# A change to a kernel

A Trainium2 kernel in raw Bass. Each change is traced through the code before it is run; then its result is given, and at the end why.

## The inputs

From the reference program:

~~~python
D_MODEL = 1024
BATCH = 1
SEQ = 1024
DEPTH = 2
N_META = 16
CHUNK = 64
META_PAD = CHUNK - N_META
D_MIX = D_MODEL
LRU_WIDTH = D_MIX // 2
LRU_HEADS = 8
LRU_HEAD_DIM = LRU_WIDTH // LRU_HEADS
LRU_C = 8.0
CONV_WIDTH = 4
CONV_LEFT = 2
CONV_RIGHT = CONV_WIDTH - 1 - CONV_LEFT
GLA_WIDTH = D_MIX - LRU_WIDTH
GLA_HEADS = 4
GLA_DV = GLA_WIDTH // GLA_HEADS
GLA_DK = GLA_DV // 2
GLA_RANK = 16
GLA_GATE_NORM = 16.0
D_FF = 4 * D_MODEL
EPS = 1e-6
IN_WIDTHS = [LRU_WIDTH, LRU_WIDTH,
             GLA_HEADS * GLA_DK, GLA_HEADS * GLA_DK,
             GLA_WIDTH, GLA_WIDTH,
             GLA_RANK, GLA_RANK]
D_IN = int(sum(IN_WIDTHS))
IN_SPLITS = [int(s) for s in np.cumsum(IN_WIDTHS)[:-1]]
kernel_name = "bidir_hymba_rglru_gla_block"
_drawn_inputs = setup_inputs
def setup_inputs(seed: int = 0) -> dict:
    key = jax.random.key(seed)
    ks = iter(jax.random.split(key, 40))
    nrm = lambda shape, scale: jax.random.normal(next(ks), shape, jnp.float32) * scale
    gain = lambda shape: 1.0 + nrm(shape, 0.05)
    def lam(shape):
        u = jax.random.uniform(next(ks), shape, jnp.float32, 0.9, 0.999)
        s = u ** (1.0 / LRU_C)
        return jnp.log(s) - jnp.log1p(-s)
    L = DEPTH
    return {
        "x": nrm((BATCH, SEQ, D_MODEL), 1.0),
        "meta_tokens": nrm((N_META, D_MODEL), 1.0),
        "norm_mix_pre": gain((L, D_MODEL)),
        "norm_mix_post": gain((L, D_MODEL)),
        "norm_mlp_pre": gain((L, D_MODEL)),
        "norm_mlp_post": gain((L, D_MODEL)),
        "w_in": nrm((L, D_MODEL, D_IN), D_MODEL ** -0.5),
        "conv_w": nrm((L, CONV_WIDTH, LRU_WIDTH), CONV_WIDTH ** -0.5),
        "conv_b": nrm((L, LRU_WIDTH), 0.01),
        "lru_wa_f": nrm((L, LRU_HEADS, LRU_HEAD_DIM, LRU_HEAD_DIM), LRU_HEAD_DIM ** -0.5),
        "lru_ba_f": nrm((L, LRU_WIDTH), 0.01),
        "lru_wx_f": nrm((L, LRU_HEADS, LRU_HEAD_DIM, LRU_HEAD_DIM), LRU_HEAD_DIM ** -0.5),
        "lru_bx_f": nrm((L, LRU_WIDTH), 0.01),
        "lru_lambda_f": lam((L, LRU_WIDTH)),
        "lru_wa_b": nrm((L, LRU_HEADS, LRU_HEAD_DIM, LRU_HEAD_DIM), LRU_HEAD_DIM ** -0.5),
        "lru_ba_b": nrm((L, LRU_WIDTH), 0.01),
        "lru_wx_b": nrm((L, LRU_HEADS, LRU_HEAD_DIM, LRU_HEAD_DIM), LRU_HEAD_DIM ** -0.5),
        "lru_bx_b": nrm((L, LRU_WIDTH), 0.01),
        "lru_lambda_b": lam((L, LRU_WIDTH)),
        "gla_wg_f": nrm((L, GLA_RANK, GLA_HEADS * GLA_DK), GLA_RANK ** -0.5),
        "gla_bg_f": nrm((L, GLA_HEADS * GLA_DK), 0.1),
        "gla_wg_b": nrm((L, GLA_RANK, GLA_HEADS * GLA_DK), GLA_RANK ** -0.5),
        "gla_bg_b": nrm((L, GLA_HEADS * GLA_DK), 0.1),
        "gla_head_norm": gain((L, GLA_WIDTH)),
        "w_out": nrm((L, D_MIX, D_MODEL), D_MIX ** -0.5),
        "w_mlp_up": nrm((L, D_MODEL, D_FF), D_MODEL ** -0.5),
        "w_mlp_down": nrm((L, D_FF, D_MODEL), D_FF ** -0.5),
    }
def setup_inputs(seed=0):
    import zlib
    import numpy as np
    out = dict(_drawn_inputs(seed))
    spreads = {}
    factors = {'lru_ba_f': 51.006,
     'lru_bx_f': 34.426,
     'lru_ba_b': 47.313,
     'lru_bx_b': 31.446,
     'gla_bg_f': 3.101,
     'gla_bg_b': 3.131}
    for name, (base, spread) in spreads.items():
        noise = np.random.default_rng([zlib.crc32(name.encode()), seed]).standard_normal(out[name].shape)
        drawn = base * np.exp(spread * noise) if base else spread * noise
        out[name] = __import__('jax').numpy.asarray(drawn.astype(out[name].dtype))
    for name, factor in factors.items():
        out[name] = (out[name] * factor).astype(out[name].dtype)
    return out
~~~

## The kernel

This version passes the check below. Parts that the changes do not touch are left out, as marked.

~~~python
import concourse.bass as bass
from concourse import mybir
from contextlib import ExitStack
from dataclasses import dataclass
L = 2
D = 1024
N_META, SEQ = 16, 1024
NT = N_META + SEQ
NB, BN = 3, 348
NP = NB * BN
KT = D // 128
LW, LT = 512, 4
DK, DV, HEADS, RANK = 64, 128, 4, 16
C, NC = 104, NT // 104
MID = C // 2 - 1
F_TILES, GROUPS, GT = 32, 8, 4
# ... lines 17 to 20 left out
UNITS = U_MLP + 8 * GROUPS
PAIRS = UNITS // 2
# ... lines 23 to 33 left out
J_O, J_MLP = 44, 52
NJ = J_MLP + 12 * GROUPS
SET_JOBS = ((NJ + 1) // 2, NJ // 2)
MIDDLE = GROUPS - 2
SKIPPED = 8 * MIDDLE
COUNTED_UNITS, COUNTED_PAIRS, COUNTED_TILES = UNITS - SKIPPED, PAIRS - SKIPPED // 2, F_TILES - GT * MIDDLE
PRODUCTS, OPERANDS, WEIGHT_SUMS = 7, 14, 8
(UP_A11, UP_S1, UP_S2, UP_S4, UP_S3, UP_A12, UP_A22,
 DN_S4, DN_S3, DN_A11, DN_S1, DN_S2, DN_A12, DN_A22) = range(OPERANDS)
# ... lines 43 to 57 left out
def j_down(g, m): return J_MLP + 12 * g + GT + m
PRE_MIX, POST_MIX, PRE_MLP, POST_MLP, NEXT_PRE_MIX = range(5)
LATE = ((2, 4), (3, KT))
BANKS = 2 * NB
NX, QT = NB * KT // 2, KT // 2
SQ_RING = 3
FIRST = 3
X_PER = LT + HEADS + 2 * NX
# ... lines 66 to 99 left out
def total(per_phase, l, phase):
    return sum(per_phase(i // 2, i % 2) for i in range(2 * l + phase))
def whole(l, phase): return KT - LATE[l][phase]
def whole_adds(l, phase): return max(whole(l, phase) - 1, 0)
def per_block(l, phase): return LATE[l][phase] - (whole(l, phase) == 0)
def adds(l, phase): return whole_adds(l, phase) + projected_tokens(l, phase).nb * per_block(l, phase)
# ... lines 106 to 153 left out
def trunk_kernel(nc, x_in, w_units, w_zg, w_gates, w_decay, params, h_out):
# ... lines 155 to 160 left out
    with ctx:
# ... lines 162 to 166 left out
        w_raw = sb("w_raw", [128, 2, 8, 128])
# ... lines 168 to 235 left out
        wslots = (w_hl[:, 0], w_hl[:, 1], w_third, w_fourth, *w_out)
# ... lines 237 to 286 left out
        w_loaded = [sem(f"w_loaded{i}") for i in range(2)]
        w_rounded = sem("w_rounded")
        w_ready = sem("w_ready")
# ... lines 290 to 294 left out
        x_loaded = [sem(f"x_loaded{n}") for n in range(NX)]
        mm_done = sem("mm_done")
        ps_free = [sem("ps_free_a"), sem("ps_free_b")]
        x_hi, x_lo = sem("x_hi"), sem("x_lo")
# ... lines 299 to 318 left out
        sq_y, acc_done = sem("sq_y"), sem("acc_done")
# ... lines 320 to 341 left out
        def done(l, j):
            return l * NJ + j + 1
# ... lines 344 to 347 left out
        def _(sp):
            sp.sem_inc(w_ready, 2)
            for s in (mm_done, *ps_free, ylru_done, lru_h, a_lo):
# ... lines 351 to 357 left out
            def pair(l, i, count=None):
                for s in range(2):
                    sp.wait_ge(w_ready, (l * COUNTED_PAIRS + (i if count is None else count)) * 2 + s + 1)
                    sp.dma_start(w_raw[:, s], w_units[l, i * 2 + s]).then_inc(w_loaded[s], 16)
# ... lines 362 to 368 left out
            def middle_group(l, g, last):
# ... lines 370 to 397 left out
                when_split(DN_A11)
                raw_load(l, g, 2, 1, Q_A22)
                if not last:
# ... lines 401 to 411 left out
            def first_quarters(l):
                for raw, quarter in ((0, Q_A11), (1, Q_A21)):
                    sp.wait_ge(w_ready, (l * COUNTED_PAIRS + U_MLP // 2 + 4) * 2 + raw + 1)
# ... lines 415 to 417 left out
                sp.wait_ge(mm_done, FIRST + done(l, j_up(0, GT - 1)))
# ... lines 419 to 421 left out
                sp.wait_ge(mm_done, FIRST + done(l, j_down(0, 7)))
                raw_load(l, 1, 3, 0, Q_A12)
                t_load(l, 2, T2, 0)
            for l in range(L):
                pair(l, 0)
                if l == 0:
                    for n in range(2, NX):
                        load_x(n)
                else:
                    sp.wait_ge(mm_done, FIRST + done(l - 1, J_SG[0]))
# ... lines 432 to 448 left out
        def _(pool):
# ... lines 450 to 465 left out
            def split(l, i, s, before, slot):
                unit = (l * COUNTED_PAIRS + i) * 2 + s
                pool.wait_ge(w_loaded[s], 16 * (l * COUNTED_PAIRS + i + 1))
                before() if callable(before) else pool.wait_ge(mm_done, FIRST + before)
                pool.sem_inc(waited_pool, 1)
                nc.gpsimd.tensor_scalar(slot[:, 0], w_raw[:, s], 1.0, 1.0, ALU.mult, ALU.mult).then_inc(w_rounded, 1)
                pool.wait_ge(w_rounded, unit + 1)
                nc.gpsimd.tensor_tensor(slot[:, 1], w_raw[:, s], slot[:, 0].bitcast(f32), ALU.subtract).then_inc(w_ready, 1)
            def split_pair(l, i, before0, before1, slots=(0, 1)):
                for s, before in ((0, before0), (1, before1)):
                    split(l, i, s, before, wslots[slots[s]])
            def downs(l, g, before0, before1):
                i0 = U_MLP // 2 + 4 * g
                split_pair(l, i0 + 2, before0, before1)
                split_pair(l, i0 + 3, done(l, j_down(g, 1)), done(l, j_down(g, 3)))
            def split_gates(l, t):
                pool.wait_ge(gatew_loaded, 16 * (l * LT + t + 1))
                pool.wait_ge(mm_done, FIRST + (done(l, j_lru(t - 1, 3)) if t > 0 else l * NJ))
                pool.sem_inc(waited_pool, 1)
                nc.gpsimd.tensor_scalar(gates_hl[:, 0], gates_raw[:, :, :], 1.0, 1.0, ALU.mult, ALU.mult).then_inc(gates_hi, 1)
                pool.wait_ge(gates_hi, l * LT + t + 1)
                nc.gpsimd.tensor_tensor(gates_hl[:, 1], gates_raw[:, :, :], gates_hl[:, 0].bitcast(f32), ALU.subtract)\
                    .then_inc(gates_ready, 1)
# ... lines 489 to 496 stand in the diff
                        nc.gpsimd.tensor_scalar(wslots[s][:, 0], w_raw[:, s], 1.0, 1.0, ALU.mult, ALU.mult).then_inc(w_rounded, 1)
                pool.wait_ge(zgw_loaded, 16 * (l + 1))
                pool.sem_inc(waited_pool, 1)
                nc.gpsimd.tensor_scalar(zg_hl[:, :, 0], zg_raw[:, :, :], 1.0, 1.0, ALU.mult, ALU.mult).then_inc(zgw_step, 1)
                pool.wait_ge(zgw_step, l + 1)
                nc.gpsimd.tensor_tensor(zg_hl[:, :, 1], zg_raw[:, :, :], zg_hl[:, :, 0].bitcast(f32), ALU.subtract)\
                    .then_inc(zgw_ready, 1)
                split(l, 1, 0, done(l, j_gate(0)), wslots[1])
                split_gates(l, 0)
                split(l, 1, 1, done(l, j_x(0)), wslots[0])
                split(l, 2, 0, done(l, j_v(0)), wslots[1])
                split_gates(l, 1)
                split(l, 2, 1, done(l, j_x(1)), wslots[0])
                split(l, 3, 0, done(l, j_gate(1)), wslots[1])
                split(l, 3, 1, done(l, j_v(1)), wslots[0])
                split_gates(l, 2)
                split(l, 4, 0, done(l, j_x(2)), wslots[1])
                split(l, 4, 1, done(l, j_gate(2)), wslots[0])
                split(l, 5, 0, done(l, j_v(2)), wslots[1])
                split_gates(l, 3)
                split(l, 5, 1, done(l, j_x(3)), wslots[0])
# ... lines 518 to 522 left out
                pool.wait_ge(x_lo, l * X_PER + NX + LT)
# ... lines 524 to 527 left out
                split(l, U_MLP // 2 + 1, 0, done(l, J_O + 4), wslots[0])
                pool.wait_ge(x_lo, l * X_PER + NX + LT + HEADS + behind_mixer(l).pieces)
                split(l, U_MLP // 2 + 1, 1, done(l, J_O + 5), wslots[1])
# ... lines 531 to 534 left out
                g, i0 = GROUPS - 1, units_before_last() // 2
                split(l, i0, 0, lambda: pool.wait_ge(part_done, parts_before(l, MIDDLE) + HALVES[l].jobs * 6), wslots[0])
                split(l, i0, 1, done(l, j_down(MIDDLE, 7)), wslots[1])
                def by_units(i):
                    split_pair(l, i0 + i, done(l, j_up(g, 2)), done(l, j_up(g, 3)))
                def by_late_slots(i):
                    split(l, i0 + i, 0, done(l, j_down(g - 1, 7)), wslots[2])
                    pool.wait_ge(y_summed, 8 * (l + 1))
                    split(l, i0 + i, 1, done(l, J_O + 7), wslots[3])
# ... lines 544 to 551 left out
        def _(pe):
            def product(out, w, xs, first, last, t=FULL):
                for n, (wp, xp) in enumerate(((w[0], xs[0]), (w[0], xs[1]), (w[1], xs[0]))):
                    for b in range(t.nb):
                        ins = nc.tensor.matmul(out[:, b, 0:t.width(b)], wp, xp[:, t.used(b)],
                                               start=first and n == 0, stop=last and n == 2)
                return ins
            def wslot(s, k):
                return wslots[s][:, 0, k, :], wslots[s][:, 1, k, :]
# ... lines 561 to 564 left out
            def unit_job(l, unit, s, jp, jx, out=None):
                pe.wait_ge(w_ready, l * COUNTED_UNITS + unit + 3)
# ... lines 567 to 570 left out
                ins.then_inc(mm_done, 1)
            def take_sum_bank(l, norm, b):
                pe.wait_ge(sum_read, sum_index(l, norm, b) + 1)
            def add_piece(l, norm, n, sbase):
                t, b, first, last = of_norm(l, norm), n // QT, n % QT == 0, n % QT == QT - 1
                if first:
                    take_sum_bank(l, norm, b)
                if sbase == 0:
                    pe.wait_ge(sq_added, n + 1)
                    nc.tensor.matmul(sum_bank(l, norm, b), ones[:, :], sq(t, n)[:, 0, :], start=first, stop=last)\
                        .then_inc(sum_done if last else sq_read, 1)
# ... lines 582 to 584 left out
                nc.tensor.matmul(sum_bank(l, norm, b), ones[:, :], sq(t, n)[:, 1, :], start=False, stop=last)\
                    .then_inc(sum_done if last else sq_read, 1)
            def first_pair(l, norm, unit, j, slots, xbase, sbase, last_sum):
# ... lines 588 to 595 left out
                for n in range(t.pieces):
                    m, b = piece(n)
                    late = b == t.nb - 1
                    lag = [k - QT for k in (m, m + 1) if k >= QT] if late else [m, m + 1]
                    at_start = n == 0 and sbase == 0
                    if at_start:
                        take_set(l, j)
                        take_set(l, j + 1)
                        for u in range(2):
                            pe.wait_ge(w_rounded, u + 1)
# ... lines 606 to 608 left out
                        for u in range(2):
                            pe.wait_ge(w_ready, u + 3)
                            for k in (m, m + 1):
                                hi_passes(u, b, k, (1,))
                    else:
                        if n == 0:
                            pe.wait_ge(w_ready, l * COUNTED_UNITS + unit + 3)
# ... lines 616 to 619 left out
                        if n == 0:
                            pe.wait_ge(w_ready, l * COUNTED_UNITS + unit + 1 + 3)
# ... lines 622 to 625 left out
                    pe.wait_ge(x_lo, xbase + n + 1)
                    for k in (m, m + 1):
                        first = lo_pass(0, b, k)
                    if n == t.pieces - 1:
                        first.then_inc(mm_done, 1)
# ... lines 631 to 634 left out
                for k in range(QT, KT):
                    hi_passes(1, t.nb - 1, k)
                for k in range(QT, KT):
                    ins = lo_pass(1, t.nb - 1, k)
                ins.then_inc(mm_done, 1)
            def by_blocks(l, phase, units, slots, xs, sums):
                t, late, j0, first_block = projected_tokens(l, phase), LATE[l][phase], j_late(l, phase), total(blocks, l, phase)
                per_unit, last_k = late // len(units), len(xs) - 1
                def job(b, u, ks):
                    q = b * late + u
                    if ks[0] == 0:
# ... lines 646 to 653 left out
                        if b == 0 and u % per_unit == 0:
                            pe.wait_ge(w_ready, l * COUNTED_UNITS + units[u // per_unit] + 3)
# ... lines 656 to 665 left out
                    if ks[-1] == last_k:
                        ins.then_inc(block_done if b < t.nb - 1 else mm_done, 1)
# ... lines 668 to 674 left out
            def row_sum(l, phase, b):
                norm = POST_MIX + 2 * phase
                take_sum_bank(l, norm, b)
                pe.wait_ge(acc_done, total(adds, l, phase) + whole_adds(l, phase) + (b + 1) * per_block(l, phase))
                nc.tensor.matmul(sum_bank(l, norm, b), ones[:, :], acc[:, projected_tokens(l, phase).cols(b)], start=True, stop=True)\
                    .then_inc(sum_done, 1)
            def lru_gates(l, t):
                pe.wait_ge(gates_ready, l * LT + t + 1)
                pe.wait_ge(xc_split, l * LT + t + 1)
                for n in range(4):
                    j = j_lru(t, n)
                    take_set(l, j)
                    product(ps(j), (gates_hl[:, 0, n, :], gates_hl[:, 1, n, :]), (xc_hl[:, 0, :], xc_hl[:, 1, :]), True, True)\
                        .then_inc(mm_done, 1)
            def decays(l, n):
# ... lines 690 to 695 left out
                ins.then_inc(mm_done, 1)
            def down_unit(l, g, i, first_unit, lows):
                s, t = i % 2, behind_mixer(l)
                pe.wait_ge(w_ready, l * COUNTED_UNITS + first_unit + i + 3)
                order = ((0, (0, 1, 2)), (1, (0, 1)), (0, (3,)), (1, (2, 3))) if i == 0 else ((0, range(GT)), (1, range(GT)))
                for m, ks in order:
# ... lines 702 to 710 left out
                    if ks[-1] == 3:
                        ins.then_inc(mm_done, 1)
            def middle_group(l, g):
# ... lines 714 to 757 left out
                for part in range(PRODUCTS):
# ... lines 759 to 762 left out
                    for h in range(t.jobs):
# ... lines 764 to 781 left out
                        else:
                            ins.then_inc(mm_done, GT + KT)
# ... lines 784 to 795 left out
            def unit_with(l, unit, j, hooks):
                pe.wait_ge(w_ready, l * COUNTED_UNITS + unit + 3)
                take_set(l, j)
                for k in range(KT):
                    ins = product(ps(j), wslot(1 - unit % 2, k), xtile(k), k == 0, k == KT - 1)
                    if k == KT - 1:
                        ins.then_inc(mm_done, 1)
                    for work, args in hooks.get(k, ()):
                        work(l, *args)
            def gla(l, xbase):
# ... lines 806 to 828 left out
                def scores(l, c):
# ... lines 830 to 837 left out
                    for d in range(2):
                        for j in range(2):
                            for r in range(2):
# ... lines 841 to 843 left out
                                if c in J_CHUNK_SCORES and (d, j, r) == (0, 0, 0):
                                    ins.then_inc(mm_done, 1)
# ... lines 846 to 876 left out
                def gate_part(h, k):
                    if k == 0:
                        pe.wait_ge(w_ready, l * COUNTED_UNITS + U_SG + h + 3)
                        take_set(l, J_SG[h])
                    ins = product(ps(J_SG[h]), wslot(1 - h % 2, k), xtile(k), k == 0, k == KT - 1)
                    if k == KT - 1:
                        ins.then_inc(mm_done, 1)
                def out_part(s, k):
                    pe.wait_ge(x_lo, xbase + NX + k + 1)
                    t = behind_mixer(l)
                    return product(ps(J_O + s, t=t), wslot(1 - s, k), xtile(k), k == 0, k == KT - 1, t)
# ... lines 888 to 894 left out
                for c in range(NC):
                    if c + 1 < NC:
                        scores(l, c + 1)
                    outputs(c)
                    if c < len(beside):
                        for h, k in beside[c]:
                            gate_part(h, k)
                    elif c == 7:
                        pe.wait_ge(w_ready, l * COUNTED_UNITS + U_OUT + 3)
                        take_set(l, J_O)
                        out_part(0, 0)
                    elif c == 8:
# ... lines 907 to 914 stand in the diff
                for k in range(LT):
                    out_part(1, k)
                for s, k in [(s, k) for k in range(LT, KT - 2) for s in range(2)] + [(0, KT - 2), (0, KT - 1), (1, KT - 2), (1, KT - 1)]:
                    ins = out_part(s, k)
                    if k == KT - 1:
                        ins.then_inc(mm_done, 1)
            pe.wait_ge(const_ready, 1)
            pe.wait_ge(banks_zeroed, 2)
            for l in range(L):
                xbase = l * X_PER
                first_pair(l, PRE_MIX, 0, j_x(0), (0, 1), xbase, l * 2 * NX, (l - 1, 1, behind_mixer(l - 1).nb - 1) if l > 0 else None)
# ... lines 926 to 932 left out
                ins.then_inc(mm_done, 1)
# ... lines 934 to 953 left out
                first_pair(l, PRE_MLP, U_MLP, J_MLP, (4, 5), xbase + NX + LT + HEADS, l * 2 * NX + NX, (l, 0, behind_mixer(l).nb - 1))
# ... lines 955 to 958 left out
                with pe.Fori(1, GROUPS - 1) as g:
                    middle_group(l, g)
                g = GROUPS - 1
                pe.wait_ge(b12_loaded, 64 * (l + 1))
                for i in range(GT):
                    if l == L - 1 and i == 1:
                        pe.wait_ge(part_added, HALVES[l].added_before + HALVES[l].added * (GROUPS - 1))
# ... lines 966 to 969 left out
                by_blocks(l, 1, range(units_before_last() + GT + first, units_before_last() + 2 * GT), (0, 1, 2, 3)[first:] if l < L - 1 else (2, 3, 0, 1),
                          [(act_hi[:, k, :], act_lo[:, k, :]) for k in range(GT)],
                          {(1, 1, 2): 0, (2, 3, 2): 1} if l < L - 1 else {(b, 2, 0): b - 1 for b in range(1, TAIL.nb)})
                if l == L - 1:
                    row_sum(l, 1, TAIL.nb - 1)
        @block.scalar
        def _(act):
# ... lines 977 to 984 left out
            def split_hi_and_square(l, gain, n, read, t):
                m, b = piece(n)
                for k in range(2):
                    ins = nc.scalar.activation(X[:, m + k, 0, t.cols(b)], Y[:, m + k, t.cols(b)], ACT.Copy,
# ... lines 989 to 993 left out
            def last_sum(l, norm):
                log_mean(l, norm, of_norm(l, norm).nb - 1)
                inv_root(l, norm, of_norm(l, norm).nb - 1)
            def load_old(n, source, t):
                act.dma_start(h_old(t, n), stream(source, n, t)).then_inc(hold_loaded[n % 3], 16)
            def square_out(l, m, j, phase):
                act.wait_ge(ps_free[j % 2], FIRST + l * SET_JOBS[j % 2] + j // 2 + 1)
                if m >= 3:
                    act.wait_ge(acc_done, total(adds, l, phase) + m - 2)
                out, c = acc if m == 0 else T[2 + m % 2], projected_tokens(l, phase).all()
                nc.scalar.activation(out[:, c], Y[:, m, c], ACT.Square).then_inc(sq_y, 1)
            def square_block(l, phase, b, u):
                t, late, j = projected_tokens(l, phase), LATE[l][phase], j_late(l, phase) + u
                p = ring_place(l, phase, b, u)
                if b < t.nb - 1:
                    act.wait_ge(block_free, total(blocks, l, phase) + b * late + u + 1)
                else:
                    act.wait_ge(ps_free[j % 2], FIRST + l * SET_JOBS[j % 2] + j // 2 + 1)
                straight = u == 0 and whole(l, phase) == 0
                if p >= 2 * t.nb and not straight:
# ... lines 1014 to 1019 stand in the diff
                def squares_of(b, us):
                    for u in us:
                        square_block(l, phase, b, u)
                def root(norm, b):
                    log_mean(l, norm, b)
                    inv_root(l, norm, b)
                def new_piece(n):
                    m, b = piece(n)
                    act.wait_ge(y_new, total(pieces, l, phase) + n + 1)
                    if not last:
                        split_hi_and_square(l + phase, (P_GMLP, P_GMIX)[phase], n, (l * 2 + phase + 1) * NB * (QT - 1), t)
                    if n + 3 < t.pieces and not last:
# ... lines 1032 to 1038 stand in the diff
                            square_block(l, phase, b, u)
                            if u == 2:
                                root(norm, b - 1)
                            if u % 2 == 1 and (b, u) >= (1, 5):
                                new_piece((b - 1) * QT + (u - 5) // 2)
                    root(norm, t.nb - 1)
                    for n in range(t.pieces - QT - 2, t.pieces):
                        new_piece(n)
                    return
                root(norm, 0)
                squares_of(1, first)
                new_piece(0)
                squares_of(1, second)
                if t is LAST:
                    new_piece(1)
                    new_piece(2)
                    root(norm, 1)
                    new_piece(3)
                    new_piece(4)
                    log_mean(l, norm + 1, 0)
                    new_piece(5)
                    new_piece(6)
                    inv_root(l, norm + 1, 0)
                    new_piece(7)
                else:
                    new_piece(1)
                    squares_of(2, first)
                    new_piece(2)
                    root(norm, 1)
                    squares_of(2, second)
                    new_piece(3)
                    new_piece(4)
                    root(norm, 2)
                    new_piece(5)
                    new_piece(6)
                    log_mean(l, norm + 1, 0)
                    for n in range(7, NX - 1):
                        new_piece(n)
# ... lines 1077 to 1079 left out
                    new_piece(NX - 1)
# ... lines 1081 to 1089 left out
            for n in range(NX):
# ... lines 1091 to 1098 left out
            for l in range(L):
                xbase = l * X_PER + NX
                last_sum(l, PRE_MIX)
                nc.scalar.preload_act_table_set("sigmoid_and_others")
                for t in range(LT):
                    for n, (out, bias) in enumerate(((lr[:, 0], P_BAF), (li[:, 0], P_BXF), (lr[:, 1], P_BAB), (li[:, 1], P_BXB))):
# ... lines 1105 to 1107 left out
                        act.wait_ge(mm_done, FIRST + done(l, j))
# ... lines 1109 to 1128 left out
                    act.wait_ge(mm_done, FIRST + done(l, J_W[n]))
# ... lines 1130 to 1148 left out
                def values_out(first_row, last_row):
                    for n in range(first_row, last_row):
                        h, (first, count) = n // len(ROW_PARTS), ROW_PARTS[n % len(ROW_PARTS)]
                        act.wait_ge(g_vt, l * NR + n + 1)
                        nc.scalar.activation(v_tok[0:C, first:first + count, h * DV:(h + 1) * DV],
                                             banks[0:C, 6 + n % 2, 0:count * DV].rearrange("p (c v) -> p c v", v=DV), ACT.Copy)\
# ... lines 1155 to 1170 left out
                def scores_out(c):
                    bank = 4 if c == 0 else 6
                    act.wait_ge(g_s, l * NC + c + 1)
                    nc.scalar.activation(by_rows(ki[0:C, :, c * C:(c + 1) * C]),
                                         banks[0:C, bank:bank + 2, 0:2 * C].rearrange("p r (j c) -> p r j c", j=2), ACT.Copy).then_inc(p_fwd, 1)
                act.wait_ge(qk_made, (l + 1) * 8)
                for n in range(NC - 1):
# ... lines 1178 to 1180 left out
                    nc.scalar.activation(keys_t[0:C, n % 2].rearrange("p i n -> p (i n)"), banks[0:C, 6, :], ACT.Copy)\
# ... lines 1182 to 1187 left out
                def lru_hi(t):
                    if t == 0:
                        act.wait_ge(mm_done, FIRST + done(l, J_SG[3]))
                    nc.scalar.activation(X[:, t, 0, 0:out.n], gg[:, t, out.valid()], ACT.Copy).then_inc(x_hi, 1)
# ... lines 1192 to 1202 left out
                def head_hi(h):
                    act.wait_ge(o_gated, l * HEADS + h + 1)
                    nc.scalar.activation(X[:, LT + h, 0, 0:out.n], qi[:, slot(h), out.valid()], ACT.Copy).then_inc(x_hi, 1)
# ... lines 1206 to 1228 left out
                act.wait_ge(x_lo, xbase + LT + HEADS)
                if l > 0:
                    act.wait_ge(h_stored, 16 * 2 * NX * l)
# ... lines 1232 to 1237 left out
                def hidden(g, i, lows):
# ... lines 1239 to 1246 left out
                    nc.scalar.activation(act_hi[:, i, c], T[2 + i % 2][:, c], ACT.Copy).then_inc(a_hi, 1)
                def rounded(g, operand, first=False):
# ... lines 1249 to 1256 left out
                    nc.scalar.activation(wslots[W_SLOT[operand]][:, 0], r_first[:, :, :] if first else raws[raw], ACT.Copy).then_inc(wpart_hi, 1)
                def middle_group(g, first, last):
# ... lines 1259 to 1266 left out
                    def copied(product, chain, q):
                        act.wait_ge(up_done, PRODUCTS * n + product + 1)
                        nc.scalar.activation(by_up_blocks(l, quarter(l, q)), up_banks(l, chain), ACT.Copy).then_inc(up_copied, 1)
# ... lines 1270 to 1272 left out
                    def high(part, source):
# ... lines 1274 to 1281 left out
                        nc.scalar.activation(sum_part(l, sum_hi, part), source, ACT.Copy).then_inc(xpart_hi, 1)
                    def when_added(parts):
                        act.wait_ge(part_done, parts_before(l, g) + HALVES[l].jobs * parts)
                    act.wait_ge(mm_done, FIRST + done(l, j_down(g - 1, 7)))
# ... lines 1286 to 1310 left out
                    if not last:
# ... lines 1312 to 1318 left out
                    rounded(g, DN_A11)
                    square(3, (1, 0))
                    for place, (part, source, operand) in enumerate(((X_B11, (0, 0), DN_S1), (X_T1, (0, 1), DN_S2))):
                        high(part, quarter(l, source))
                        rounded(g, operand)
                        if not last:
# ... lines 1325 to 1333 left out
                    if not last:
# ... lines 1335 to 1339 left out
                def scale_x(half):
                    for k in range(2):
                        m = 2 * half + k
                        ins = nc.scalar.activation(x_scaled[:, k, 0:2 * w], Y[:, m, 0:2 * w], ACT.Copy,
                                                   scale=par[:, l, P_GMLP + m:P_GMLP + m + 1])
                    ins.then_inc(x_rescaled, 1)
                def round_t(half):
                    for n, part in enumerate((T1, T2, T3, T4)):
                        act.wait_ge(t_summed, 8 * l + 4 * half + (4 if part >= T3 else (1, 3)[part]))
                        nc.scalar.activation(t_high[part][:, :, 0:w], t_made[part][:, :, 0:w], ACT.Copy).then_inc(t_rounded, 1)
# ... lines 1350 to 1359 left out
                act.wait_ge(mm_done, FIRST + done(l, J_O + 7))
# ... lines 1361 to 1371 left out
                act.wait_ge(mm_done, FIRST + done(l, j_down(0, 5)))
# ... lines 1373 to 1377 left out
                act.wait_ge(h_stored, 16 * (2 * NX * l + out.pieces))
                for i in range(GT):
                    hidden(GROUPS - 1, i, lows_before_last(l))
# ... lines 1381 to 1384 left out
                if l == L - 1:
                    for n in range(2 * out.nb):
# ... lines 1387 to 1390 left out
                for m in range(whole(l, 1)):
                    square_out(l, m, j_down(GROUPS - 1, m), 1)
                update(l, 1, h_mid[l], h_out[l])
            act.wait_ge(h_stored, 16 * total(pieces, L, 0))
        @block.vector
        def _(dve):
            V = nc.vector
            def scaled_out(l, jp, jx, jd, out, rows=128, factor=None):
                dve.wait_ge(mm_done, FIRST + jd)
# ... lines 1400 to 1405 left out
            def add_square(l, phase, m):
                dve.wait_ge(sq_y, total(squares, l, phase) + m + 1)
                if m >= 2:
                    dve.wait_ge(acc_done, total(adds, l, phase) + m - 1)
                c = projected_tokens(l, phase).all()
                V.tensor_tensor(acc[:, c], acc[:, c], T[2 + m % 2][:, c], ALU.add).then_inc(acc_done, 1)
            def add_block(l, phase, b, u):
                t, late, p = projected_tokens(l, phase), LATE[l][phase], ring_place(l, phase, b, u)
                dve.wait_ge(sq_y, total(squares, l, phase) + whole(l, phase) + b * late + u + 1)
                if whole_adds(l, phase) + p > 0:
                    dve.wait_ge(acc_done, total(adds, l, phase) + whole_adds(l, phase) + p)
                a = acc[:, t.cols(b)]
                V.tensor_tensor(a, a, late_square(t, p), ALU.add).then_inc(acc_done, 1)
            def projected(l, phase, j0, add):
                t = behind_mixer(l)
                for m in range(whole(l, phase)):
                    j = j0 + m
                    dve.wait_ge(mm_done, FIRST + done(l, j))
# ... lines 1424 to 1428 left out
            def block_out(l, phase, b, u, add):
                t, late, j = projected_tokens(l, phase), LATE[l][phase], j_late(l, phase) + u
                q = b * late + u
                if b < t.nb - 1:
                    dve.wait_ge(block_done, total(blocks, l, phase) + q + 1)
                else:
                    dve.wait_ge(mm_done, FIRST + done(l, j))
                y, out = Y[:, KT - late + u, t.cols(b)], block_bank(j_late(l, phase), q)[:, 0:t.bn]
                ins = V.tensor_tensor(y, out, y, ALU.add) if add else V.tensor_copy(y, out)
                ins.then_inc(block_free if b < t.nb - 1 else ps_free[j % 2], 1)
            def add_halves(n):
                dve.wait_ge(sq_h, n + 1)
                s = sq(FULL, n)
                V.tensor_tensor(s[:, 0, :], s[:, 0, :], s[:, 1, :], ALU.add).then_inc(sq_added, 1)
            def split_lo(l, gain, n, xbase, t):
                m, b = piece(n)
                dve.wait_ge(x_hi, xbase + n + 1)
                for k in range(2):
                    ins = V.scalar_tensor_tensor(out=X[:, m + k, 1, t.cols(b)], in0=Y[:, m + k, t.cols(b)],
# ... lines 1448 to 1465 stand in the diff
                        old = X[:, m:m + 2, 0, c].bitcast(f32)
                    else:
                        dve.wait_ge(hold_loaded[n % 3], 16 * ((l * 2 + phase) * (NX // 3) + n // 3 + 1))
                        old = h_old(t, n)
                    for k in range(2):
# ... lines 1471 to 1476 stand in the diff
                    for u in us:
                        block_out(l, phase, b, u, add)
                def sums(b, us):
                    for u in us:
                        add_block(l, phase, b, u)
                if last:
                    for b in range(t.nb):
                        for u in range(late):
                            block_out(l, phase, b, u, add)
                            if u >= 2:
                                add_block(l, phase, b, u - 1)
                            if u % 2 == 0 and (b, u) >= (1, 4):
                                new_piece((b - 1) * QT + (u - 4) // 2)
                        add_block(l, phase, b, late - 1)
                    for n in range(t.pieces - QT - 2, t.pieces):
                        new_piece(n)
                    return
# ... lines 1494 to 1500 stand in the diff
                if t is LAST:
                    out(1, range(1, 2))
                    split_lo(*next_gain, 0, xbase, t)
                    sums(1, range(1))
                    new_piece(1)
                    out(1, range(2, 3))
                    sums(1, range(1, 3))
                    for n in range(2, t.pieces):
                        new_piece(n)
                else:
                    out(1, second)
                    sums(1, first)
# ... lines 1513 to 1520 stand in the diff
                    for n in range(4, NX):
                        new_piece(n)
                if not last:
                    split_lo(*next_gain, t.pieces - 1, xbase, t)
            for b in (NB - 1, 2 * NB - 1):
                V.memset(banks[:, b, FULL.width(NB - 1):BN], 0.0).then_inc(banks_zeroed, 1)
            dve.wait_ge(banks_zeroed, 2)
            lam, sp, nsp = (par[:, :, c:c + 8] for c in (P_LAM, P_SP, P_NSP))
# ... lines 1529 to 1550 left out
            def first_weights_lo(s):
                dve.wait_ge(w_rounded, s + 1)
                V.tensor_tensor(wslots[s][:, 1], w_raw[:, s], wslots[s][:, 0].bitcast(f32), ALU.subtract).then_inc(w_ready, 1)
            first_weights_lo(0)
            for n in range(NX):
# ... lines 1556 to 1561 left out
                if 3 <= n < NX - 1:
                    series_term(2 * (NX - 1 - n) - 1)
            series_end()
            for l in range(L):
                xbase = l * X_PER + NX
# ... lines 1567 to 1604 left out
                def branch_split(t):
                    if t > 0:
                        dve.wait_ge(mm_done, FIRST + done(l, j_lru(t - 1, 3)))
# ... lines 1608 to 1610 left out
                    V.tensor_tensor(xc_hl[:, 1, :], xc[:, :], xc_hl[:, 0, :].bitcast(f32), ALU.subtract).then_inc(xc_split, 1)
# ... lines 1612 to 1632 left out
                def decay_sums(n):
# ... lines 1634 to 1636 left out
                    V.tensor_tensor(d_n, d_n, log_term, ALU.subtract).then_inc(decay_step, 1)
# ... lines 1638 to 1649 left out
                    V.tensor_tensor(d_n.rearrange("p (c t) -> p c t", t=C), by_chunk,
                                    b_mid[:, n, :].unsqueeze(2).to_broadcast([128, NC, C]), ALU.subtract).then_inc(d_ready, 1)
                if l > 0:
                    dve.wait_ge(h_stored, 16 * 2 * NX * l)
                dve.wait_ge(rs_ready, sum_index(l, PRE_MIX, NB))
                dve.wait_ge(mm_done, FIRST + done(l, j_x(0)))
# ... lines 1656 to 1686 left out
                V.tensor_tensor(fac[:, 0:2, :], b_tot[:, 0:2, :], b_mid[:, 0:2, :], ALU.subtract).then_inc(fac_step, 1)
                V.tensor_tensor(fac[:, 2:4, :], b_tot[:, 2:4, ::-1], b_mid[:, 2:4, ::-1], ALU.subtract).then_inc(fac_step, 1)
# ... lines 1689 to 1728 left out
                def lru_lo(t):
                    dve.wait_ge(x_hi, xbase + t + 1)
                    V.tensor_tensor(X[:, t, 1, 0:kept.n], gg[:, t, kept.valid()], X[:, t, 0, 0:kept.n].bitcast(f32), ALU.subtract)\
                        .then_inc(x_lo, 1)
# ... lines 1733 to 1746 left out
                def head_lo(h):
                    dve.wait_ge(x_hi, xbase + LT + h + 1)
                    V.tensor_tensor(X[:, LT + h, 1, 0:kept.n], qi[:, slot(h), kept.valid()], X[:, LT + h, 0, 0:kept.n].bitcast(f32), ALU.subtract)\
                        .then_inc(x_lo, 1)
# ... lines 1751 to 1777 left out
                def group(g, jd, lows, last_group=False):
                    def relu(i):
                        jp = J_MLP + i
                        dve.wait_ge(mm_done, FIRST + jd + i + 1)
# ... lines 1782 to 1785 left out
                    def hidden_lo(i):
                        dve.wait_ge(a_hi, lows + i + 1)
                        V.tensor_tensor(act_lo[:, i, kept.all()], T[2 + i % 2][:, kept.all()], act_hi[:, i, kept.all()].bitcast(f32), ALU.subtract)\
# ... lines 1789 to 1813 left out
                def down_sum(m, jd, first):
                    jp = J_MLP + GT + m
                    dve.wait_ge(mm_done, FIRST + jd + GT + m + 1)
# ... lines 1817 to 1827 left out
                def weights_low(g, operand, first=False):
                    slot = wslots[W_SLOT[operand]]
                    dve.wait_ge(wpart_hi, operands_before(l, g) + operand + 1)
                    V.tensor_tensor(slot[:, 1], r_first[:, :, :] if first else raws[W_RAW[operand]], slot[:, 0].bitcast(f32), ALU.subtract).then_inc(wpart_ready, 1)
# ... lines 1832 to 1836 left out
                def middle_group(g, first, last):
# ... lines 1838 to 1850 left out
                    def hidden_difference(out, a, b):
                        V.tensor_tensor(out, a, b, ALU.subtract).then_inc(xsum_made, 1)
                    def low(part, source):
                        dve.wait_ge(xpart_hi, PRODUCTS * n + part + 1)
                        V.tensor_tensor(sum_part(l, sum_lo, part), source, sum_part(l, sum_hi, part).bitcast(f32), ALU.subtract)\
                            .then_inc(xpart_lo, 1)
                    def add_part(job):
# ... lines 1858 to 1860 left out
                        else:
                            dve.wait_ge(mm_done, FIRST + l * NJ + J_MLP + 12 * g + 12)
# ... lines 1863 to 1874 left out
                    def add_half(first):
                        for job in range(first * t.jobs // 2, (first + 1) * t.jobs // 2):
                            add_part(job)
                    b11, b12, b21, b22 = (quarter(l, (i, j)) for i in range(2) for j in range(2))
                    when_summed(g, SUM_UP_S1)
                    weights_sum(g, SUM_UP_S3, 1, 0, 1, ALU.subtract)
                    when_summed(g, SUM_UP_S3)
                    V.tensor_tensor(raws[0], r_first[:, :, :] if first else raws[2], raws[0], ALU.subtract).then_inc(wsum_made, 1)
                    weights_low(g, UP_S1, first)
# ... lines 1884 to 1886 left out
                    weights_sum(g, SUM_UP_S4, 2, 3, 0, ALU.subtract)
                    weights_low(g, UP_S2)
                    if first:
                        spread()
                    weights_low(g, UP_S4)
                    weights_low(g, UP_S3)
                    weights_low(g, UP_A12)
# ... lines 1894 to 1900 left out
                    weights_low(g, UP_A22)
                    when_loaded(g, 3, 2)
                    when_summed(g, SUM_DN_S1)
                    weights_sum(g, SUM_DN_S3, 0, 3, 0, ALU.subtract)
                    when_summed(g, SUM_DN_S3)
                    weights_sum(g, SUM_DN_S2, 3, 1, 3, ALU.subtract)
# ... lines 1907 to 1911 left out
                    weights_sum(g, SUM_DN_S4, 2, 2, 3, ALU.subtract)
                    dve.wait_ge(up_done, PRODUCTS * n + UP_2 + 1)
                    up_sum(2, (0, 0), None)
                    weights_low(g, DN_S4)
                    relu(2, (0, 0))
                    low(X_B22, b22)
                    dve.wait_ge(act_sq, l * F_TILES + g * GT + 2)
                    hidden_difference(t3[:, :, 0:t.width], b22, b12)
                    weights_low(g, DN_S3)
                    dve.wait_ge(up_done, PRODUCTS * n + UP_4 + 1)
                    V.scalar_tensor_tensor(out=by_up_blocks(l, b21), in0=up_banks(l, 0), scalar=0.0, in1=by_up_blocks(l, half_rs(l, 0)),
# ... lines 1923 to 1933 stand in the diff
                    dve.wait_ge(xsum_made, 4 * n + SUM_T1 + 1)
                    hidden_difference(b22, b22, b12)
                    add_half(3)
                    low(X_T1, b12)
                    add_half(4)
                    weights_low(g, DN_S2)
                    add_half(5)
                    low(X_T2, b22)
                    add_half(6)
                    weights_low(g, DN_A12)
                    add_half(7)
                    low(X_B21, b21)
                    add_half(8)
# ... lines 1947 to 1949 left out
                    weights_low(g, DN_A22)
                    add_half(9)
                    low(X_T4, b21)
                    add_half(10)
                    if not last:
                        first_up_sum(g + 1)
                    add_half(11)
                    if not last:
                        weights_low(g + 1, UP_A11)
                    add_half(12)
                    add_half(13)
# ... lines 1961 to 1977 left out
                first, second = slice(0, w), slice(w, 2 * w)
                def x_sums(half):
# ... lines 1980 to 1990 left out
                    V.tensor_tensor(made[T1], x_scaled[:, :, second], x_scaled[:, :, first], ALU.subtract).then_inc(t_summed, 1)
                    from_x(made[T3], second, x_scaled[:, :, second], ALU.subtract)
                    dve.wait_ge(t_summed, before + 1)
                    from_x(made[T2], second, made[T1], ALU.subtract)
                    dve.wait_ge(t_summed, before + 3)
                    from_x(made[T4], first, made[T2], ALU.subtract)
                def x_low(half, part):
                    dve.wait_ge(t_rounded, 8 * l + 4 * half + part + 1)
                    dve.wait_ge(t_summed, 8 * l + 4 * half + 4)
                    V.tensor_tensor(t_low[part][:, :, 0:w], t_made[part][:, :, 0:w], t_high[part][:, :, 0:w].bitcast(f32), ALU.subtract)\
                        .then_inc(t_split, 1)
                dve.wait_ge(rs_ready, sum_index(l, PRE_MLP, kept.nb))
                group(0, l * NJ + J_MLP, l * COUNTED_TILES)
                dve.wait_ge(h_stored, 16 * (2 * NX * l + kept.pieces))
                for m in range(KT):
                    if m == KT - 1:
                        first_up_sum(1, True)
                        weights_low(1, UP_A11)
# ... lines 2009 to 2014 left out
                def spread():
                    for j in (j_down(0, 6), j_down(0, 7)):
                        dve.wait_ge(ps_free[j % 2], FIRST + freed(l, j))
                    for h in range(2):
                        V.tensor_tensor(out_quarter(l, 1, 0, h), out_quarter(l, 1, 0, h), out_quarter(l, 1, 1, h), ALU.subtract).then_inc(y_spread, 1)
# ... lines 2020 to 2025 left out
                dve.wait_ge(part_added, HALVES[l].added_before + HALVES[l].added * GROUPS - HALVES[l].added)
                group(GROUPS - 1, l * NJ + j_up(GROUPS - 1, 0), lows_before_last(l), l == L - 1)
                projected(l, 1, j_down(GROUPS - 1, 0), True)
                update(l, 1, P_GMLPPOST)
def kernel(**inputs):
# ... lines 2031 to 2045 left out
    for l in range(L):
# ... lines 2047 to 2053 left out
        for g in range(GROUPS):
            for i in range(GT):
                w_units[l, U_MLP + 8 * g + i] = out_tile(up, 128 * (GT * g + i))
                if 0 < g < GROUPS - 1:
# ... lines 2058 to 2094 left out
~~~

## The check

Each version is built for the chip and then run in the instruction-level simulator with its race detector on. The run must end, and the outputs must be finite and agree with the reference within bounds. A version can fail by a data race, a semaphore race, a deadlock, NaN or inf, wrong values, a read of memory that it has not written, or a refusal by the build. The simulator fills memory that was never written with NaN and refuses most reads of bytes that still belong to an earlier tile.

## Change 1, to the kernel above

~~~diff
--- before.py
+++ after.py
@@ -489,8 +489,7 @@
             for l in range(L):
                 if l > 0:
                     split(l, 0, 0, done(l - 1, j_down(GROUPS - 1, 1)), wslots[0])
-                    pool.wait_ge(acc_done, total(adds, l - 1, 1) + whole_adds(l - 1, 1) + LATE[l - 1][1])
-                    split(l, 0, 1, done(l - 1, j_down(GROUPS - 1, 3)), wslots[1])
+                    pool.wait_ge(x_lo, l * X_PER + NX - 1)
                 else:
                     for s in range(2):
                         pool.wait_ge(w_loaded[s], 16)
@@ -907,8 +906,8 @@
                         out_part(0, 1)
                     else:
                         out_part(0, 2)
-                        out_part(0, 3)
                     squares(c)
+                out_part(0, 3)
                 pe.wait_ge(w_ready, l * COUNTED_UNITS + U_OUT + 1 + 3)
                 pe.wait_ge(o_copied, (l + 1) * NC)
                 pe.wait_ge(ss_log, (l + 1) * NC)
@@ -1014,6 +1013,11 @@
                     act.wait_ge(acc_done, total(adds, l, phase) + whole_adds(l, phase) + p - 2 * t.nb + 1)
                 out = acc[:, t.cols(b)] if straight else late_square(t, p)
                 nc.scalar.activation(out, Y[:, KT - late + u, t.cols(b)], ACT.Square).then_inc(sq_y, 1)
+            def second_unit_hi(l):
+                act.wait_ge(mm_done, FIRST + done(l - 1, j_down(GROUPS - 1, 3)))
+                act.wait_ge(w_loaded[1], 16 * (l * COUNTED_PAIRS + 1))
+                act.wait_ge(w_ready, l * COUNTED_UNITS + 3)
+                nc.scalar.activation(wslots[1][:, 0], w_raw[:, 1], ACT.Copy).then_inc(w_rounded, 1)
             def update(l, phase, source, target):
                 t, late, norm = projected_tokens(l, phase), LATE[l][phase], POST_MIX + 2 * phase
                 last = t is TAIL
@@ -1032,7 +1036,12 @@
                         load_old(n + 3, source, t)
                     act.dma_start(stream(target, n, t), Y[:, m:m + 2, t.cols(b)]).then_inc(h_stored, 16)
                 first, second = range(late // 2), range(late // 2, late)
-                squares_of(0, range(late))
+                if phase == 1 and not last:
+                    squares_of(0, first)
+                    second_unit_hi(l + 1)
+                    squares_of(0, second)
+                else:
+                    squares_of(0, range(late))
                 if last:
                     for b in range(1, t.nb):
                         for u in range(late):
@@ -1448,18 +1457,22 @@
                                                  scalar=par[:, l, gain + m + k:gain + m + k + 1],
                                                  in1=X[:, m + k, 0, t.cols(b)].bitcast(f32), op0=ALU.mult, op1=ALU.subtract)
                 ins.then_inc(x_lo, 1)
+            def second_unit_lo(l):
+                dve.wait_ge(w_rounded, l * COUNTED_UNITS + 2)
+                V.tensor_tensor(wslots[1][:, 1], w_raw[:, 1], wslots[1][:, 0].bitcast(f32), ALU.subtract).then_inc(w_ready, 1)
             def update(l, phase, gain):
                 t, done_before, late, add = projected_tokens(l, phase), total(pieces, l, phase), LATE[l][phase], phase == 1
                 xbase = l * X_PER + NX + LT + HEADS if phase == 0 else (l + 1) * X_PER
                 next_gain = (l + phase, (P_GMLP, P_GMIX)[phase])
                 last = t is TAIL
-                def new_piece(n):
+                def new_piece(n, behind_scale=(), behind_sum=()):
                     m, b = piece(n)
                     c = t.cols(b)
                     y = Y[:, m:m + 2, c]
                     if m == 0:
                         dve.wait_ge(rs_ready, sum_index(l, POST_MIX + 2 * phase, b) + 1)
                     V.tensor_tensor(y, y, rs[:, c].unsqueeze(1).to_broadcast([128, 2, t.bn]), ALU.mult).then_inc(y_scaled, 1)
+                    out(t.nb - 1, behind_scale)
                     dve.wait_ge(y_scaled, done_before + n + 1)
                     if last:
                         dve.wait_ge(x_loaded[b * t.bn // LAST.bn * 2 + m // 4], 32)
@@ -1471,6 +1484,7 @@
                         ins = V.scalar_tensor_tensor(out=y[:, k], in0=y[:, k], scalar=par[:, l, gain + m + k:gain + m + k + 1],
                                                      in1=old[:, k], op0=ALU.mult, op1=ALU.add)
                     ins.then_inc(y_new, 1)
+                    out(t.nb - 1, behind_sum)
                     if n >= (1 if t is FULL else 2) and not last:
                         split_lo(*next_gain, n - 1, xbase, t)
                 def out(b, us):
@@ -1494,7 +1508,10 @@
                 first, second = range(late // 2), range(late // 2, late)
                 out(0, range(1))
                 add_square(l, phase, KT - late - 1)
-                out(0, range(1, late))
+                out(0, range(1, late - 1))
+                if phase == 1:
+                    second_unit_lo(l + 1)
+                out(0, range(late - 1, late))
                 sums(0, range(late))
                 out(1, first)
                 new_piece(0)
@@ -1513,8 +1530,11 @@
                     new_piece(1)
                     sums(1, second)
                     out(2, first)
-                    new_piece(2)
-                    out(2, second)
+                    if phase == 1:
+                        new_piece(2, second[:1], second[1:])
+                    else:
+                        new_piece(2)
+                        out(2, second)
                     sums(2, first)
                     new_piece(3)
                     sums(2, second)
@@ -1923,11 +1943,11 @@
                                            op0=ALU.max, op1=ALU.mult).then_inc(relu_made, 1)
                     low(X_T3, t3[:, :, 0:t.width])
                     add_half(0)
+                    weights_low(g, DN_A11)
+                    add_half(1)
                     dve.wait_ge(act_sq, l * F_TILES + g * GT + 3)
                     dve.wait_ge(xsum_made, 4 * n + SUM_T3 + 1)
                     hidden_difference(b12, b12, b11)
-                    weights_low(g, DN_A11)
-                    add_half(1)
                     low(X_B11, b11)
                     add_half(2)
                     weights_low(g, DN_S1)
~~~

### Trace

1. Hunks in order.
 - Pool, layer start for l > 0: `split(l, 0, 1, ...)` and its `acc_done` wait go. `pool.wait_ge(x_lo, l * X_PER + NX - 1)` comes in.
 - PE, `gla`: `out_part(0, 3)` moves from before `squares(9)` to behind the chunk loop.
 - ScalarE: new `second_unit_hi(l)` writes `wslots[1][:, 0]` from `w_raw[:, 1]` and raises `w_rounded`. `update` calls it between the two halves of `squares_of(0, ...)` when phase is 1 and not last.
 - VectorE: new `second_unit_lo(l)` writes `wslots[1][:, 1]` and raises `w_ready`. `new_piece` gains two lists of `out` jobs. `out(0, ...)` is cut around `second_unit_lo`, and `new_piece(2)` absorbs `out(2, second)` in phase 1.
 - VectorE, `middle_group`: `weights_low(g, DN_A11)` and `add_half(1)` move ahead of `hidden_difference(b12, b12, b11)` and its two waits.

2. Which calls pair up? On ScalarE the call needs `phase == 1 and not last`. On VectorE the `last` branch returns earlier, so the call also needs phase 1 with `t` not `TAIL`. With L = 2, the `l == L - 1` branches put `TAIL` in the last layer's phase 1, so each call runs once, at l = 0, with argument 1. The pool's `l > 0` branch dropped exactly one split, unit 0/s = 1 of layer 1. Producers replace it one for one: one `w_rounded`, one `w_ready`.

3. Counts, with CU = COUNTED_UNITS. `sp.sem_inc(w_ready, 2)` offsets `w_ready` by 2.
 - The pool's `split(1, 0, 0)` takes `w_rounded` to CU + 1 and waits for that; its low part takes `w_ready` to CU + 3.
 - ScalarE waits `w_ready >= CU + 3`, then takes `w_rounded` to CU + 2.
 - VectorE waits `w_rounded >= l * COUNTED_UNITS + 2`, then takes `w_ready` to CU + 4.
 - Can ScalarE's increment satisfy the pool's wait for CU + 1? It comes only after the pool's low part, which stands behind that wait, so it cannot.

4. Can the pool's next increments overtake the new pair? The next split is `split(l, 1, 0, done(l, j_gate(0)), wslots[1])`. `j_gate(0)` is the second job of `first_pair`, and that function does `pe.wait_ge(w_ready, l * COUNTED_UNITS + unit + 1 + 3)`, i.e. CU + 4, before it. The pool therefore raises either semaphore again only after VectorE's `w_ready`, hence after ScalarE's `w_rounded`. The zg split between uses neither `w_rounded` nor `w_ready`. No semaphore race on these counts.

5. Memory of the second unit. `w_raw[:, 1]`: ScalarE waits `w_loaded[1]` at 16 * (CP + 1), the value the pool used. The reload in `pair(1, 1)` for s = 1 waits `w_ready >= CU + 4`, which VectorE's last read raises. `wslots[1]`: ScalarE waits `done(0, j_down(7, 3))`, the same release the removed split named for this slot. VectorE's write of `[:, 1]` follows through `w_rounded`, and PE reads after CU + 4. Each access has an order.

6. Did the removed `acc_done` wait guard bytes? It stood for whole_adds + LATE[0][1] = 3 + 4 adds, that is, through block 0. The late squares go on in blocks 1 and 2, reusing places (`p >= 2 * t.nb`), so a ring in this slot would not have been guarded by that wait anyway. The slot's release is the `mm_done` wait, which remains on ScalarE. Where `late_square` lives is in left-out lines.

7. Operand legality. A ScalarE Copy from a raw `[128, 8, 128]` tile into a slot's high half already exists in `rounded`: `nc.scalar.activation(wslots[...][:, 0], ..., ACT.Copy)`. The VectorE subtraction is textually the body of `first_weights_lo`. Both operands are SBUF with all 128 partitions from partition 0; the quadrant hazard the Trainium skill describes for two SBUF inputs starting in different quadrants does not arise.

8. Does the new chain deadlock? l = 0, phase 1: late = 4, first = (0, 1), second = (2, 3).
 - VectorE: `out(0, 0)`, `add_square(3)`, `out(0, 1..2)`, then `second_unit_lo`, then `out(0, 3)`.
 - ScalarE: squares of u = 0, 1 need `block_free` from outs 0 and 1, both before VectorE's new wait. `second_unit_hi` then needs `mm_done` of `j_down(7, 3)`, the DMA, and the pool's unit 0.
 - `add_square(3)` needs `sq_y` of `square_out` m = 3, issued before `update`.
 - The pool's unit 0 needs `j_down(7, 1)`. Its printed preceding late-slot splits wait on `y_summed`, `J_O + 7` and earlier jobs.
 - PE blocks may stall for a bank while VectorE waits, but the four whole jobs precede `by_blocks`. ScalarE squares u = 2, 3 come after `second_unit_hi`, so there is no cycle.

9. The pool's `x_lo` wait. l = 1: 32 + 12 - 1 = 43. Layer 0 uses X_PER = 32. In layer 1's first norm, `new_piece(n)` splits piece n - 1 for n = 1..11, giving 11 increments, 43. Those need PE's last row sum in `first_pair`, whose weights are units 0 and 1, both finished before by pool and VectorE. zg is needed only later by PE, behind `first_pair`. Thus the wait is reached.

10. `new_piece(2, second[:1], second[1:])`: slices are range(2, 3) and range(3, 4); `out` is defined by call time. `t.nb - 1` = 2 for FULL. Piece 2 is m = 4, block 0; the out jobs write Y planes 6 and 7 in block 2 columns, disjoint. Would `out(2, 3)` wait for something behind it? PE's job (2, 3) holds `row_sum` of block 1, which needs its four adds; `sums(1, second)` comes before `out(2, first)`. The previous row's bank read is in `root(norm, 0)`, which is earlier on ScalarE. ScalarE's root for block 1 waits on `new_piece(2)`, whose `y_new` is issued before `out(2, 3)`. `out(2, 2)` does precede that `y_new`, but job (2, 2) needs no row sum after block 0's. No circle.

11. Phase 0 and LAST: `out(0, range(1, late - 1))` plus `out(0, range(late - 1, late))`. For late = 2 that is empty then u = 1; for late = 3, u = 1 then u = 2. The same jobs run in the same order.

12. PE: the else branch serves c = 9, so k = 3 was after k = 2 and stays before `out_part(1, k)`; all 8 k's remain with the same start and stop. `squares(9)` now runs without the preceding `x_lo` wait for lru piece 3. Its body is left out; the printed lines show no use of X there.

13. `middle_group`: does anything before `weights_low(DN_A11)` or `add_half(1)` need the T1 difference? ScalarE's order is `rounded(g, DN_A11)`, `square(3, ...)`, high of X_B11, then high of X_T1, so DN_A11's high half precedes T1's use. Half 1 is the rest of down product 0: DN_S4 with X_B22, both low halves already issued. The `act_sq` and `SUM_T3` waits still stand immediately before the in-place write of `b12`, and `low(X_B11, b11)` still follows. `xsum_made` keeps its order.

14. `waited_pool` gets one increment fewer; no printed line waits on it.

15. Weighing: the riskiest access is ScalarE's write of `wslots[1][:, 0]`, closed by its `mm_done` wait on `j_down(GROUPS - 1, 3)`, with the shared counts closed by `w_ready >= CU + 3` and PE's CU + 4. Residual risk lies in left-out bodies. The forecast is that the version passes.

Verdict before the run: it passes the check (chance of passing: 86 in 100).

### Result

The version passed the check. It also gave the right result on a Trainium2 chip.

## Why change 1 passed

A near version deadlocked:

~~~text
DeadlockException: Deadlock detected!
simulate(): machine quiescent with 5 timeline(s) still parked — deadlock:
  Core 0: DVE waits for ACT, ACT waits for DVE.
  The program has branches, so an instruction said to be still to come may never run.
  Core 0: DVE is stuck at I-14281 (EventSemaphore, just before kernel.py:1427): sq_y (Sem184) is 26 and must be >= 27. ACT I-11623 (Activation, kernel.py:1015) would add 1, but comes 1 instruction after I-11622, where ACT is stuck; 44 more instructions would add to it.
[cut]
~~~

From that version to this one:

~~~diff
--- before.py
+++ after.py
@@ -1473,5 +1473,5 @@
                         dve.wait_ge(rs_ready, sum_index(l, POST_MIX + 2 * phase, b) + 1)
                     V.tensor_tensor(y, y, rs[:, c].unsqueeze(1).to_broadcast([128, 2, t.bn]), ALU.mult).then_inc(y_scaled, 1)
-                    out(b + 1, behind_scale)
+                    out(t.nb - 1, behind_scale)
                     dve.wait_ge(y_scaled, done_before + n + 1)
                     if last:
@@ -1485,5 +1485,5 @@
                                                      in1=old[:, k], op0=ALU.mult, op1=ALU.add)
                     ins.then_inc(y_new, 1)
-                    out(b + 1, behind_sum)
+                    out(t.nb - 1, behind_sum)
                     if n >= (1 if t is FULL else 2) and not last:
                         split_lo(*next_gain, n - 1, xbase, t)
~~~

The easiest place to break was the moved block-2 work inside `new_piece(2, second[:1], second[1:])`. In layer 0, phase 1, `late` is 4, so `second` is u = 2 and 3. Piece 2 scales block 0, but the moved jobs belong to block 2. `out(t.nb - 1, ...)` with `t.nb` = 3 names that block, and each `block_out` there raises `ps_free`.

The near version wrote `out(b + 1, ...)`. With b = 0 it repeated block 1's u = 2 and 3, and block 2's were never issued. The message fits: phase 0 contributes 6 + 3·2 = 12 squares, and 12 + 4 + 2·4 + 2 + 1 = 27, so VectorE stood in `add_block` for block 2, u = 2. ScalarE was one instruction short of that square; its wait is likely the `ps_free` one, which only the missing `block_out` would raise. The message does not name that semaphore.

What the repeated adds into block 1's `Y` would have done to the values was not run to an output.

The moved weight split also holds: `second_unit_hi` waits for `j_down(GROUPS - 1, 3)`, `w_loaded[1]` and the pool's low half, and `second_unit_lo` waits for its `w_rounded`.

The deciding rule comes from the code: every block and unit that is squared must first be issued once by `block_out`.

The trace in hindsight. The forecast was right. Step 10 decided it: it gave `t.nb - 1` = 2, planes 6 and 7, and followed PE's row sum of block 1 to show no circle; the near version broke in this very argument. Steps 4, 6, 9, 12 and 14 leaned on left-out lines: the number of `j_gate(0)`, the place of `late_square`, PE's first use of zg, the body of `squares`, and any wait on `waited_pool`. The pass settles those doubts for the simulator's check; the chip run gave the right result.

To carry over. When a change moves per-block output jobs into a helper that works on another block, work out the block index at the one call that passes jobs, and check that each (block, unit) that is squared later is still issued exactly once before it.
